# A change to a kernel

A Trainium2 kernel in raw Bass. Each change is traced through the code before it is run; then its result is given, and at the end why.

## The inputs

From the reference program:

~~~python
D_MODEL = 2048
BATCH = 1
SEQ = 256
DEPTH = 1
GRID_W = 64
CTX_LEN = 256
EPS = 1e-6
MLA_HEADS = 8
MLA_NOPE = 128
MLA_ROPE = 64
MLA_V = 128
MLA_Q_RANK = 512
MLA_KV_RANK = 512
MLA_SCALE = (MLA_NOPE + MLA_ROPE) ** -0.5
ROPE_BASE = 10000.0
NA_HEADS = 4
NA_HEAD_DIM = 128
NA_KH = 8
NA_KW = 16
NA_SCALE = NA_HEAD_DIM ** -0.5
FN_GROUPS = 4
FN_CH = 128
MLA_WIDTH = MLA_HEADS * MLA_V
NA_WIDTH = NA_HEADS * NA_HEAD_DIM
FN_WIDTH = FN_GROUPS * FN_CH
MIX_WIDTH = MLA_WIDTH + NA_WIDTH + FN_WIDTH
IN_SPLITS = (MLA_Q_RANK, MLA_KV_RANK, MLA_ROPE, NA_WIDTH, NA_WIDTH, NA_WIDTH, FN_WIDTH)
IN_COLS = sum(IN_SPLITS)
D_FF = 5632
CONV_W = 3
Q_BLOCK = 128
HEAD_DIM = 64
A_Q_HEADS = 16
A_KV_HEADS = 4
A_GROUP = A_Q_HEADS // A_KV_HEADS
WINDOW = 128
B_HEADS = 16
BLOCK = 128
D_FF_2 = ((8 * D_MODEL // 3 + 255) // 256) * 256
A_Q_W = A_Q_HEADS * HEAD_DIM
A_KV_W = A_KV_HEADS * HEAD_DIM
B_W = B_HEADS * HEAD_DIM
IN_WIDTH = sum(IN_SPLITS_2)
_drawn_inputs = setup_inputs
def setup_inputs(seed=0):
    out = dict(first_inputs(seed))
    for name, value in second_inputs(seed + 1).items():
        if name != "x":
            out[name + "_2"] = value
    return out
def setup_inputs(seed=0):
    import zlib
    import numpy as np
    out = dict(_drawn_inputs(seed))
    spreads = {}
    factors = {'g_attn': 7.577,
     'g_ffn': 3.292,
     'g_q': 8.0,
     'g_kv': 8.0,
     'na_rpb': 8.0,
     'conv_b': 4.058,
     'norm_mix_g_2': 5.144,
     'sink_logits_2': 17.777,
     'norm_ffn_g_2': 4.065,
     'norm_final_g_2': 7.653}
    for name, (base, spread) in spreads.items():
        noise = np.random.default_rng([zlib.crc32(name.encode()), seed]).standard_normal(out[name].shape)
        drawn = base * np.exp(spread * noise) if base else spread * noise
        out[name] = __import__('jax').numpy.asarray(drawn.astype(out[name].dtype))
    for name, factor in factors.items():
        out[name] = (out[name] * factor).astype(out[name].dtype)
    return out
~~~

## The kernel

This version passes the check below. Parts that the changes do not touch are left out, as marked.

~~~python
from contextlib import ExitStack
import numpy as np
import concourse.bass as bass
from concourse import mybir
F32 = mybir.dt.float32
F32R = mybir.dt.float32r
ALU = mybir.AluOpType
ACT = mybir.ActivationFunctionType
AX_X = mybir.AxisListType.X
P = 128
D = 2048
T = 256
KT = D // P
FF = 5632
FT = FF // P
R = 4
LEAD = R
CH = 1024
GW = 512
CPG = KT // 2
EPS = 1e-6
BIG = 1e30
MLA_H, NOPE, ROPE, VD, RANK = 8, 128, 64, 128, 512
RT = RANK // P
MLA_SCALE = (NOPE + ROPE) ** -0.5
NA_H, NA_ROWS, GRID_W, NA_KH, NA_KW = 4, 4, 64, 8, 16
# ... lines 27 to 36 left out
for _name, _n in (("c", KT), ("c_ctx", KT), ("b_mod", 6 * KT), ("g_attn", KT), ("g_ffn", KT),
                  ("g_q", RT), ("g_kv", RT), ("conv_w", 3 * 2 * FT), ("conv_b", 2 * FT),
                  ("g_final", KT), ("g_mix2", KT), ("g_ffn2", KT), ("g_final2", KT),
                  ("sink", 2 * A_H), ("eps", 1)):
# ... lines 41 to 47 left out
BASE = {}
N_CHUNKS = 0
for _s, _g, _n in STAGES:
    BASE[_s] = N_CHUNKS
# ... lines 52 to 54 left out
for _s, _k in (("ckv", 2), ("qn", 1), ("kn", 2), ("vn", 2), ("f", 1), ("ukv", 2)):
    for _i in range(CPG):
        EXTRA[BASE[_s] + _i] = _k
ATT_EXTRA = 16
for _i in range(R, 28):
# ... lines 60 to 63 left out
    for _ in range(EXTRA.get(_c, 0) + (ATT_EXTRA if _c == BASE["out"] + R - 1 else 0)):
# ... lines 65 to 69 left out
SUMS = {}
N_SUMS = 0
for _s, _n in (("cq", 4), ("ckv", 8), ("kr", 2), ("qn", 4), ("kn", 8), ("uq", 12), ("ukv", 16),
               ("out", 16), ("up", 88), ("down", 16), ("qa", 8), ("kva", 2), ("qkb", 16),
               ("gates", 32), ("bra", 16), ("brb", 16), ("out2", 16), ("up2", 88), ("down2", 16)):
    SUMS[_s] = N_SUMS
# ... lines 76 to 78 left out
for _s, _n in (("vn", 4), ("f", 2), ("ukv", 16), ("kva", 2), ("vb", 4)):
    ROWS[_s] = N_ROWS
    N_ROWS += _n
NORM = {}
# ... lines 83 to 90 stand in the diff
    f = np.float32
    n = ROPE // 4
    freqs = (f(10000.0) ** (-np.arange(n, dtype=f) / f(n))).astype(f)
    pos = np.arange(T)
# ... lines 95 to 129 left out
def two_blocks(nc, xT, ctxT, vecs_d, w_mod, w_in, w_uq, w_ukv, rpb, w_fnet, w_out, w_up, w_down,
               w_in2, w_bra, w_brb, w_out2, w_up2, w_down2,
               base_tab, rope_tab, dft_tab, na_mask, stick_tab, dist_tab, outT):
    ctx = ExitStack()
    with ctx:
        def sem(name):
            return ctx.enter_context(nc.semaphore(name))
        top = [-(-nc.sbuf_base // 32) * 32]
        def place(name, shape, dt=F32, at=None):
            size = 4 * int(np.prod(shape[1:]))
            if at is None:
                at = top[0]
                top[0] += -(-size // 32) * 32
            assert at + size <= nc.sbuf_usable_end, (name, at + size - nc.sbuf_usable_end)
            return nc.alloc_sbuf_tensor_at(name, shape, dt, offset=at), at
        raw, _ = place("raw", [P, R, CH])
        hi, _ = place("hi", [P, R, CH], F32R)
        lo, _ = place("lo", [P, R, CH], F32R)
        x, _ = place("x", [P, KT, T])
        pair, _ = place("pair", [P, KT, 2, T], F32R)
        tmp, tmp_at = place("tmp", [P, 4, T])
        base, _ = place("base", [P, 2 * P + 2])
        ident, ones, pick = base[:, 0:P], base[:, P:2 * P], base[0:4, 2 * P:2 * P + 2]
        vecs, _ = place("vecs", [P, NV])
        mod, _ = place("mod", [P, 2, 6 * KT])
        csil, _ = place("csil", [P, KT, 2])
        csplit, _ = place("csplit", [P, KT, 4], F32R)
        gain, _ = place("gain", [P, 3, KT])
        std, _ = place("std", [P, T])
        rinv, _ = place("rinv", [P, 2, T])
        small, _ = place("small", [P, 8 * 24])
        rope, rope_at = place("rope", [P, 2 * T + P])
        cos, sin, rot = rope[:, 0:T], rope[:, T:2 * T], rope[:, 2 * T:2 * T + P]
        reg = top[0]
        K1 = 1024
        ctxpair, _ = place("ctxpair", [P, KT, 2, T], F32R, reg)
        cq, _ = place("cq", [P, RT, T], at=reg + 32 * K1)
        mrows, _ = place("mrows", [P, 2, GW], at=reg + 32 * K1)
        ckv, _ = place("ckv", [P, RT, 2, T], at=reg + 36 * K1)
        cqn, _ = place("cqn", [P, RT, 2, T], F32R, reg + 44 * K1)
        ckvn, _ = place("ckvn", [P, 2, RT, 2, T], F32R, reg + 52 * K1)
        kre, _ = place("kre", [P, 2, T], at=reg + 68 * K1)
        kro, _ = place("kro", [P, 2, T], at=reg + 70 * K1)
        qn, _ = place("qn", [P, NA_H, T], at=reg + 72 * K1)
        kn, _ = place("kn", [P, NA_H, 2, T], at=reg + 76 * K1)
        vn, _ = place("vn", [P, 4, GW], at=reg + 84 * K1)
        f_sb, _ = place("f_sb", [P, 2, GW], at=reg + 92 * K1)
        ctx_x, _ = place("ctx_x", [P, KT, T], at=reg + 76 * K1)
        dft, _ = place("dft", [P, 4 * T + 2 * P], at=reg)
        wfn, _ = place("wfn", [P, FN_G, P], at=reg + 5 * K1)
        uv, _ = place("uv", [P, FN_G, 2 * T], at=reg + 7 * K1)
        spec, _ = place("spec", [P, FN_G, T], at=reg + 15 * K1)
        knope, _ = place("knope", [P, MLA_H, 2, T], at=reg)
        v_sb, _ = place("v_sb", [P, 4, MLA_H * VD], at=reg + 16 * K1)
        qnope, _ = place("qnope", [P, MLA_H, T], at=reg + 32 * K1)
        qrope, _ = place("qrope", [P, MLA_H // 2, T], at=reg + 40 * K1)
        prob, _ = place("prob", [P, 2, 2, 2 * T], at=reg + 44 * K1)
        probT, _ = place("probT", [P, 2, 4, T], at=reg + 52 * K1)
# ... lines 188 to 193 stand in the diff
        ka, _ = place("ka", [P, 2, T], at=reg + 8 * K1)
        va, _ = place("va", [P, 2, A_KV * HD], at=reg + 10 * K1)
        qkb, _ = place("qkb", [P, 2 * PAIRS, T], at=reg + 12 * K1)
        vb, _ = place("vb", [P, 2, B_H * HD], at=reg + 28 * K1)
        gates, _ = place("gates", [P, 2 * KT, T], at=reg + 36 * K1)
        W3 = 3 * P
        sa, _ = place("sa", [P, 2, 2, W3], at=reg + 68 * K1)
        saT, _ = place("saT", [P, 2, 2, W3], at=reg + 74 * K1)
        sp_, _ = place("sp_", [P, 2, 2, W3], at=reg + 80 * K1)
        zb, _ = place("zb", [P, 3, 2, W3], at=reg + 86 * K1)
        lnb, _ = place("lnb", [P, 2, W3], at=tmp_at)
        dist, _ = place("dist", [P, 2 * P], at=tmp_at + 3 * K1)
        stick, _ = place("stick", [P, 4 * P], at=rope_at)
        pair2, _ = place("pair2", [P, KT, 2, T], F32R, reg)
        ps = ctx.enter_context(nc.psum_tensor("ps", [P, 8, 512], F32))
        def vec(name, i=0, n=1, it=None, per=0):
            o = VEC[name][0] + i
            if it is None:
                return vecs[:, o:o + n]
            return vecs[:, bass.ds(it * per + o, n)]
# ... lines 214 to 216 left out
        mod_rows, mod_turned, hi_ready, lo_ready, weights_used = sem("mod_rows"), sem("mod_turned"), sem("hi_ready"), sem("lo_ready"), sem("weights_used")
        sums_ready, rows_copied = sem("sums_ready"), sem("rows_copied")
        csplit_hi, csplit_lo = sem("csplit_hi"), sem("csplit_lo")
        extra_used, mod_sum, late_mod, x_again = sem("extra_used"), sem("mod_sum"), sem("late_mod"), sem("x_again")
        silu_c, mod_ready, gain_ready = sem("silu_c"), sem("mod_ready"), sem("gain_ready")
        sq_ready, sq_used, std_ready, rinv_ready = sem("sq_ready"), sem("sq_used"), sem("std_ready"), sem("rinv_ready")
        scaled, norm_hi, norm_lo = sem("scaled"), sem("norm_hi"), sem("norm_lo")
# ... lines 224 to 229 left out
        exps, recips, probs = sem("exps"), sem("recips"), sem("probs")
        flipped, flips_copied, mixed = sem("flipped"), sem("flips_copied"), sem("mixed")
        bias_masked = sem("bias_masked")
        resid = sem("resid")
        centre, sides, silu_done, prod = sem("centre"), sem("sides"), sem("silu_done"), sem("prod")
        hid_hi, hid_lo = sem("hid_hi"), sem("hid_lo")
        tmp_read, qb_scaled, gated, merged = (sem("tmp_read"), sem("qb_scaled"),
                                                         sem("gated"), sem("merged"))
        m_hi, m_lo = sem("m_hi"), sem("m_lo")
        sw_scores, sw_biased, sw_max, sw_neg = sem("sw_scores"), sem("sw_biased"), sem("sw_max"), sem("sw_neg")
        sw_exps, sw_sum, sw_probs, sw_flip, sw_flipc = (sem("sw_exps"), sem("sw_sum"), sem("sw_probs"),
                                                       sem("sw_flip"), sem("sw_flipc"))
# ... lines 242 to 247 stand in the diff
        def slot(c):
            return position(c) % R
        def load(e, p, dst, src, it=None, per=0):
            prev = p - R
            if prev >= len(SEQ):
                e.wait_ge(lo_ready, plus(prev - N_EXTRA + 1, it, per))
            elif prev >= 0:
                kind, i = SEQ[prev]
                if kind == "weights":
                    e.wait_ge(lo_ready, plus(i + 1, it, per))
# ... lines 258 to 264 left out
        def pieces(c, *parts):
            r = raw[:, slot(c), :]
            ds = [p[:, c % R, :] for p in parts]
            if BASE["kr"] <= c < BASE["kr"] + 2:
                src = r[:, 0:CH // 2].rearrange("p (k n) -> p k n", n=ROPE)
                ds = [d.rearrange("p (k j n) -> p k j n", j=2, n=ROPE) for d in ds]
                return [[d[:, :, j] for d in ds] + [src] for j in range(2)]
            if BASE["uq"] <= c < BASE["ukv"]:
                n = 2 * 2 * (NOPE + ROPE)
                src = r[:, 0:n].rearrange("p (k m n) -> p k m n", k=2, m=2)
# ... lines 275 to 282 left out
        def split_hi(e, a, b, it=None, per=0):
            for c in range(a, min(b, N_CHUNKS)):
                e.wait_ge(landed[slot(c)], plus(16 * (position(c) // R + 1), it, 16 * per // R))
                if c >= R:
                    e.wait_ge(weights_used, plus(c - R + 1, it, per))
                for h, r in pieces(c, hi):
                    m = e.activation(h, r, ACT.Copy)
                m.then_inc(hi_ready, 1)
        def split_lo(e, a, b, it=None, per=0):
            for c in range(a, min(b, N_CHUNKS)):
                e.wait_ge(hi_ready, plus(c + 1, it, per))
                for l, h, r in pieces(c, lo, hi):
                    m = e.tensor_tensor(l, r, h.bitcast(F32), ALU.subtract)
                m.then_inc(lo_ready, 1)
                if EXTRA.get(c, 0):
                    i = SEQ[position(c) + 1][1]
                    accumulate(e, i, i + EXTRA[c])
# ... lines 300 to 332 left out
        def group(e, c0, n_chunks, kpc, w, jobs, it=None, per=0, need=None):
# ... lines 334 to 426 left out
        def _(e):
# ... lines 428 to 436 left out
            for r in range(NA_ROWS):
                a0 = NA_KH - 1 - r
                src = rpb[:, :, a0:a0 + NA_ROWS, :].rearrange("w h a c -> w h (a c)")
# ... lines 440 to 444 left out
        def squares(e, name, src, bank_free=None):
            t0, s0, idx, n = NORM[name]
            if name not in ("x", "ctx"):
                e.wait_ge(norm_lo, sum(NORM[q][3] for q in PAIRED if NORM[q][2] < idx))
            for s in range(n // 2):
                if s0 + s >= 2:
                    e.wait_ge(sq_used, s0 + s - 1)
                e.activation(tmp[:, 2 * ((s0 + s) % 2):2 * ((s0 + s) % 2) + 2, :], src(2 * s), ACT.Square)\
                    .then_inc(sq_ready, 1)
            e.wait_ge(sq_used, s0 + n // 2)
            if idx >= 1:
                e.wait_ge(rinv_ready, idx)
            e.activation(std[:], ps[:, STAT[name], 0:T], ACT.Sqrt, bias=vec("eps"), scale=1.0 / (n * P))\
                .then_inc(std_ready, 1)
        STAT = {"x": 2, "ctx": 3, "cq": 0, "ckv": 5, "ckvc": 6, "ffn": 0, "fin": 0, "mix2": 1, "ffn2": 0, "fin2": 0}
        def stats(e, name):
            t0, s0, idx, n = NORM[name]
            for s in range(n // 2):
                e.wait_ge(sq_ready, s0 + s + 1)
                for k in range(2):
# ... lines 465 to 470 stand in the diff
            e.reciprocal(rinv[:, slot, :], std[:]).then_inc(rinv_ready, 1)
            e.wait_ge(rinv_ready, idx + 1)
        def norm_scale(e, name, t, src, g, slot=0, out=None):
            n = NORM[name][0] + t
            if out is None:
                out = tmp[:, t % 4, :]
            e.scalar_tensor_tensor(out=out, in0=src, scalar=g, in1=rinv[:, slot, :], op0=ALU.mult, op1=ALU.mult)\
                .then_inc(scaled, 1)
        PAIRED = {}
        _n = 0
        for _s in ("x", "ctx", "cq", "ckv", "ckvc", "ffn", "mix2", "ffn2"):
# ... lines 482 to 489 left out
        def norm_lo_part(e, name, t, dst, shift=None):
            e.wait_ge(norm_hi, PAIRED[name] + t + 1)
            h = dst(t)[:, 0, :].bitcast(F32)
            if shift is None:
                e.tensor_tensor(dst(t)[:, 1, :], tmp[:, t % 4, :], h, ALU.subtract).then_inc(norm_lo, 1)
            else:
                e.scalar_tensor_tensor(out=dst(t)[:, 1, :], in0=tmp[:, t % 4, :], scalar=shift(t), in1=h,
                                       op0=ALU.add, op1=ALU.subtract).then_inc(norm_lo, 1)
        def norm_apply(e, name, src, g, dst, shift=None, slot=0, after=None):
            n = NORM[name][3]
            for t in range(n + 2):
                if t < n:
                    if t >= 4:
                        e.wait_ge(norm_lo, PAIRED[name] + t - 3)
                    norm_scale(e, name, t, src(t), g(t), slot)
                if t >= 2:
                    norm_lo_part(e, name, t - 2, dst, shift)
                if after is not None:
                    after(t)
        SH1, SC1, GT1, SH2, SC2, GT2 = (KT * i for i in range(6))
        def modv(which, off, t, n=1):
            return mod[:, which, off + t:off + t + n]
        SRC = {
            "x": (lambda t: x[:, t, :], lambda t: gain[:, 0, t:t + 1], lambda t: pair[:, t], lambda t: modv(0, SH1, t)),
            "ctx": (lambda t: ctx_x[:, t, :], lambda t: gain[:, 1, t:t + 1], lambda t: ctxpair[:, t],
                    lambda t: modv(1, SH1, t)),
            "cq": (lambda t: cq[:, t, :], lambda t: vec("g_q", t), lambda t: cqn[:, t], None),
            "ckv": (lambda t: ckv[:, t, 0, :], lambda t: vec("g_kv", t), lambda t: ckvn[:, 0, t], None),
# ... lines 518 to 522 left out
        def sq_src(v):
            return lambda t: v[:, t:t + 2, :]
        RES = {"out": 0, "down": 16, "out2": 32, "down2": 48}
        @block.scalar
        def _(e):
            e.wait_ge(s_vecs, 16)
            for v, name in enumerate(("c", "c_ctx")):
                e.activation(csil[:, :, v], vec(name, 0, KT), ACT.Silu).then_inc(silu_c, 1)
# ... lines 531 to 533 left out
            for g in range(8):
                split_hi(e, LEAD + g * CPG, LEAD + (g + 1) * CPG)
                e.wait_ge(weights_used, (g + 1) * CPG)
                if g >= 2:
                    e.wait_ge(mod_turned, g - 1)
# ... lines 539 to 548 stand in the diff
                split_hi(e, BASE["cq"] + LEAD + i, BASE["cq"] + LEAD + i + 1)
                for t in (2 * i, 2 * i + 1):
                    e.wait_ge(scaled, e_ctx + t + 1)
                    e.activation(ctxpair[:, t, 0, :], tmp[:, t % 4, :], ACT.Identity, bias=modv(1, SH1, t))\
                        .then_inc(norm_hi, 1)
            def upto(a, stage, n):
                b = BASE[stage] + n + LEAD
                split_hi(e, a, b)
                return b
            at = BASE["cq"] + LEAD + CPG
            at = upto(at, "ckv", CPG)
            e.wait_ge(sums_ready, SUMS["cq"] + 4)
# ... lines 561 to 591 left out
            for i in range(HEADS + 2):
# ... lines 593 to 601 left out
                if i < HEADS:
                    for t in range(2):
# ... lines 604 to 607 left out
                        src = ps[:, 2 * (i % 2) + t, :] if i < MLA_H else prob[:, i % 2, t, :]
                        e.activation(prob[:, i % 2, t, :], src, ACT.Exp, bias=small[:, 24 + n:25 + n],
                                     scale=MLA_SCALE if i < MLA_H else 1.0,
                                     accum_out=small[:, 48 + n:49 + n]).then_inc(exps, 1)
                if i >= 2:
                    h = i - 2
# ... lines 614 to 655 stand in the diff
                split_hi(e, b, b + CPG)
                for m in range(4):
                    e.wait_ge(sums_ready, SUMS["qa"] + 4 * g + m + 1)
                    e.activation(qa[:, 4 * g + m, :], tmp[:, m, :], ACT.Copy, scale=HD ** -0.5).then_inc(tmp_read, 1)
            b = BASE["kva"] + LEAD
            split_hi(e, b, b + CPG)
            e.wait_ge(weights_used, BASE["kva"] + CPG)
# ... lines 663 to 685 left out
            for i in range(PAIRS + 2):
# ... lines 687 to 703 left out
                if i < PAIRS:
# ... lines 705 to 707 left out
                    for h in range(2):
                        for b_ in range(2):
                            q = slice(0, P) if b_ == 0 else slice(P, W3)
                            k = 2 * h + b_
                            e.activation(sa[:, i % 2, h, q], sa[:, i % 2, h, q], ACT.Exp,
                                         bias=small[:, 136 + k:137 + k],
# ... lines 714 to 723 left out
            for g in range(4):
                b = BASE["brb"] + g * 4 + LEAD
                split_hi(e, b, b + 4)
                for m in range(4):
# ... lines 728 to 755 stand in the diff
                                vec("b_mod", o, 4).unsqueeze(1).to_broadcast([P, 2, 4]), ALU.add)\
                    .then_inc(mod_ready, 1)
                if g == 3:
# ... lines 759 to 765 left out
            src, g_, dst, shift = SRC["x"]
            norm_apply(e, "x", src, g_, dst, shift)
            src, g_, dst, shift = SRC["ctx"]
# ... lines 769 to 775 left out
            def upto(a, stage, n):
                b = BASE[stage] + n + LEAD
                split_lo(e, a, b)
                return b
            def sum_out(bank, out):
                e.tensor_reduce(out, ps[:, bank, :].rearrange("p (s t) -> p t s", s=2), AX_X, ALU.add)\
                    .then_inc(sums_ready, 1)
# ... lines 783 to 853 left out
            for i in range(HEADS + 2):
# ... lines 855 to 887 left out
                if i < HEADS:
                    for t in range(2):
# ... lines 890 to 894 left out
                        e.tensor_scalar(pb, pb, small[:, 72 + n:73 + n], None, ALU.mult).then_inc(probs, 1)
                if i < 8:
                    accumulate(e, 80 + 2 * i, 82 + 2 * i)
            late_bias(e, 2, 8, 12, 2)
            e.wait_ge(late_mod, 2)
# ... lines 900 to 907 stand in the diff
                        gv = None if gt is None else modv(0, gt, t)
                    else:
                        xt = x[:, bass.ds(it * per_t + t, 1), :].rearrange("p a t -> p (a t)")
                        gv = None if gt is None else mod[:, 0, bass.ds(it * per_t + gt + t, 1)]
# ... lines 912 to 986 stand in the diff
                e.wait_ge(weights_used, BASE["qa"] + (g + 1) * CPG)
                if g:
                    e.wait_ge(tmp_read, 4)
# ... lines 990 to 993 left out
            e.wait_ge(weights_used, BASE["kva"] + CPG)
# ... lines 995 to 1073 left out
            for br, stage in enumerate(("bra", "brb")):
                for g in range(4):
# ... lines 1076 to 1082 left out
                    for m in range(4):
                        t = 16 * br + 4 * g + m
                        e.wait_ge(sums_ready, SUMS[stage] + 4 * g + m + 1)
                        e.tensor_tensor(gates[:, t, :], gates[:, t, :], tmp[:, m, :], ALU.mult).then_inc(gated, 1)
                    if br:
                        for m in range(4):
                            t = 4 * g + m
                            e.wait_ge(gated, 16 + t + 1)
                            e.tensor_tensor(gates[:, t, :], gates[:, t, :], gates[:, 16 + t, :], ALU.add)\
                                .then_inc(merged, 1)
                        for m in range(4):
                            t = 4 * g + m
# ... lines 1095 to 1113 stand in the diff
        @block.tensor
        def _(e):
            e.wait_ge(s_tabs, 32)
# ... lines 1117 to 1125 left out
            for g in range(8):
# ... lines 1127 to 1129 left out
                def between(kt):
                    if kt == 0 and g >= 2:
                        e.wait_ge(mod_rows, g - 1)
                    if kt == 8 and g >= 1:
# ... lines 1134 to 1142 stand in the diff
                    for m in range(n):
                        for bk, act in zip(banks, acts):
                            r = features(e, bk + m, whi[:, m * P:(m + 1) * P], wlo[:, m * P:(m + 1) * P], act(kt),
                                         first, last)
                    return r
                return jobs
# ... lines 1149 to 1152 left out
            def normed(name):
                return lambda kt: e.wait_ge(norm_lo, PAIRED[name] + kt + 1)
# ... lines 1155 to 1278 left out
            e.wait_ge(o_lo, FN_G + HEADS)
            e.wait_ge(late_mod, 2)
            for g in range(4):
                if g >= 2:
# ... lines 1283 to 1290 stand in the diff
                e.wait_ge(norm_lo, PAIRED[name] + KT)
                with e.Fori(0, 11) as j:
                    for g in range(2):
                        e.wait_ge(sums_ready, plus(SUMS[s_up] - 4 + 4 * g, j, 8))
                        group(e, BASE[s_up] + g * CPG, CPG, 2, GW, wide([4 * g], [px]), j, 2 * CPG)
                e.wait_ge(hid_lo, 44 * (n_ffn + 1))
                with e.Fori(0, 2) as j:
                    for g in range(2):
                        e.wait_ge(sums_ready, plus(SUMS[s_down] - 4 + 4 * g, j, 8))
                        group(e, BASE[s_down] + g * FT // 2, FT // 2, 2, GW,
# ... lines 1301 to 1308 stand in the diff
            e.wait_ge(sums_ready, SUMS["qa"] + 4)
            def kva_jobs(kt, whi, wlo, first, last):
                for m in range(2):
# ... lines 1312 to 1317 left out
            e.wait_ge(sums_ready, SUMS["kva"] + 2)
# ... lines 1319 to 1406 left out
            for br, stage in enumerate(("bra", "brb")):
                for g in range(4):
                    if br or g >= 2:
                        e.wait_ge(sums_ready, SUMS[stage] + 4 * (g - 1))
                    group(e, BASE[stage] + 4 * g, 4, 2, GW, wide([4 * (g % 2)], [lambda kt: pair[:, 8 * br + kt]]))
            e.wait_ge(m_lo, KT)
            with e.Fori(0, 2) as j:
# ... lines 1414 to 1423 stand in the diff
def toeplitz(rpb):
    wide = np.zeros(rpb.shape[:2] + (2 * GRID_W - 1,), rpb.dtype)
    o = GRID_W - NA_KW
# ... lines 1427 to 1473 left out
~~~

## The check

Each version is built for the chip and then run in the instruction-level simulator with its race detector on. The run must end, and the outputs must be finite and agree with the reference within bounds. A version can fail by a data race, a semaphore race, a deadlock, NaN or inf, wrong values, a read of memory that it has not written, or a refusal by the build. The simulator fills memory that was never written with NaN and refuses most reads of bytes that still belong to an earlier tile.

## Change 1, to the kernel above

~~~diff
--- before.py
+++ after.py
@@ -83,8 +83,8 @@
 _t = 0
 for _i, (_s, _n) in enumerate((("x", KT), ("ctx", KT), ("cq", RT), ("ckv", RT), ("ckvc", RT),
                                ("ffn", KT), ("fin", KT), ("mix2", KT), ("ffn2", KT), ("fin2", KT))):
-    NORM[_s] = (_t, _t // 2, _i, _n)
-    _t += _n
+    NORM[_s] = (_t, {"cq": 0, "ckv": RT // 2, "ckvc": RT}.get(_s), _i, _n)
+    _t += 0 if _s == "fin" else _n
 def plus(base, it, per):
     return base if it is None else it * per + base
 def host_tables():
@@ -188,6 +188,8 @@
         bias, _ = place("bias", [P, NA_H, 2, T], at=reg + 60 * K1)
         late, _ = place("late", [P, 4, GW], at=reg + 80 * K1)
         hid, _ = place("hid", [P, FT, 2, T], F32R, reg)
+        sq_acc, _ = place("sq_acc", [P, 2, 2, T], at=reg + 88 * K1)
+        sq_slot, _ = place("sq_slot", [P, 2, 2, T], at=reg + 92 * K1)
         gate, _ = place("gate", [P, 4, T], at=reg + 88 * K1)
         val, _ = place("val", [P, 4, T], at=reg + 92 * K1)
         qa, _ = place("qa", [P, PAIRS, T], at=reg)
@@ -242,6 +244,8 @@
         sb_z, sb_zb, sb_ln, sb_sp, sb_suffix, sb_d, sb_a = (sem("sb_z"), sem("sb_zb"), sem("sb_ln"), sem("sb_sp"),
                                                            sem("sb_suffix"), sem("sb_d"), sem("sb_a"))
         sb_step = sem("sb_step")
+        sq_piece, sq_added, sq_sum, mix_ms, x_between = (sem("sq_piece"), sem("sq_added"), sem("sq_sum"), sem("mix_ms"),
+                                                         sem("x_between"))
         mixed2, o2_hi, o2_lo = sem("mixed2"), sem("o2_hi"), sem("o2_lo")
         stored = sem("stored")
         block = ctx.enter_context(nc.Block())
@@ -465,6 +469,34 @@
                     last = e.matmul(ps[:, STAT[name], 0:T], ones, tmp[:, 2 * ((s0 + s) % 2) + k, :],
                                     start=(s == 0 and k == 0), stop=(s == n // 2 - 1 and k == 1))
                 last.then_inc(sq_used, 1)
+        SQ = {"x": 0, "ctx": 8, "ffn": 16, "fin": 24, "ffn2": 40, "fin2": 48}
+        def square(e, n, src, scale=None):
+            if n >= 2:
+                e.wait_ge(sq_added, n - 1)
+            if scale is None:
+                e.activation(sq_slot[:, n % 2], src, ACT.Square).then_inc(sq_piece, 1)
+            else:
+                e.activation(sq_slot[:, n % 2, 0], src[:, 0], ACT.Square, scale=scale[:, 0:1])
+                e.activation(sq_slot[:, n % 2, 1], src[:, 1], ACT.Square, scale=scale[:, 1:2]).then_inc(sq_piece, 1)
+        def add_square(e, n, acc, first, apart=1):
+            e.wait_ge(sq_piece, n + 1)
+            if first:
+                e.tensor_copy(acc, sq_slot[:, n % 2]).then_inc(sq_added, 1)
+            else:
+                e.wait_ge(sq_added, n + 1 - apart)
+                e.tensor_tensor(acc, acc, sq_slot[:, n % 2], ALU.add).then_inc(sq_added, 1)
+        def sum_squares(e, n, acc, bank):
+            e.wait_ge(sq_added, n)
+            for k in range(2):
+                m = e.matmul(ps[:, bank, 0:T], ones, acc[:, k, :], start=(k == 0), stop=(k == 1))
+            m.then_inc(sq_sum, 1)
+        def root(e, name):
+            t0, s0, idx, n = NORM[name]
+            e.wait_ge(sq_sum, {"x": 1, "ctx": 2, "ffn": 3, "fin": 4, "ffn2": 6, "fin2": 7}[name])
+            if idx >= 1:
+                e.wait_ge(rinv_ready, idx)
+            e.activation(std[:], ps[:, STAT[name], 0:T], ACT.Sqrt, bias=vec("eps"), scale=1.0 / (n * P))\
+                .then_inc(std_ready, 1)
         def inv_rms(e, name, slot=0):
             idx = NORM[name][2]
             e.wait_ge(std_ready, idx + 1)
@@ -539,10 +571,14 @@
                 e.activation(mrows[0:4, g % 2, :], ps[0:4, g % 2, :], ACT.Copy).then_inc(mod_rows, 1)
                 if g == 0:
                     e.wait_ge(s_x, 16)
-                    squares(e, "x", sq_src(x))
+                    for s in range(8):
+                        square(e, SQ["x"] + s, x[:, 2 * s:2 * s + 2, :])
+                    root(e, "x")
                 if g == 2:
                     e.wait_ge(s_ctx, 16)
-                    squares(e, "ctx", sq_src(ctx_x))
+                    for s in range(8):
+                        square(e, SQ["ctx"] + s, ctx_x[:, 2 * s:2 * s + 2, :])
+                    root(e, "ctx")
             norm_hi_part(e, "x", SRC["x"][2], SRC["x"][3])
             e_ctx = NORM["ctx"][0]
             for i in range(CPG):
@@ -614,42 +650,69 @@
                     e.wait_ge(mixed, h + 1)
                     e.activation(pair[:, h, 0, :], ps[:, 6 + h % 2, 0:T], ACT.Copy).then_inc(o_hi, 1)
             for g in range(4):
-                at = upto(at, "out", (g + 1) * CPG)
-            e.wait_ge(resid, RES["out"] + 16)
-            e.wait_ge(mod_sum, 3)
-            squares(e, "ffn", sq_src(x))
+                at = upto(at, "out", min((g + 1) * CPG + CPG, 4 * CPG))
+                for i in range(2):
+                    e.wait_ge(resid, RES["out"] + 4 * g + 2 * i + 2)
+                    square(e, SQ["ffn"] + 2 * g + i, x[:, 4 * g + 2 * i:4 * g + 2 * i + 2, :])
+            root(e, "ffn")
             norm_hi_part(e, "ffn", SRC["ffn"][2], SRC["ffn"][3])
             def ffn(s_up, s_down, n_ffn, conv):
                 b = BASE[s_up]
+                split_hi(e, b + LEAD, b + LEAD + CPG)
                 with e.Fori(0, 11) as j:
-                    def tile_acts(group, buf):
-                        for m in range(4):
-                            e.wait_ge(sums_ready, plus(SUMS[s_up] + 4 * group + m + 1, j, 8))
-                            if conv:
-                                e.activation(buf[:, m, :], tmp[:, m, :], ACT.Identity,
-                                             bias=vec("conv_b", FT * group + m, 1, j, 4),
-                                             scale=vec("conv_w", 2 * FT + FT * group + m, 1, j, 4)).then_inc(centre, 1)
-                            elif group == 0:
-                                e.activation(gate[:, m, :], tmp[:, m, :], ACT.Silu).then_inc(silu_done, 1)
-                    split_hi(e, b + LEAD, b + LEAD + CPG, j, 2 * CPG)
-                    tile_acts(0, gate)
-                    if conv:
-                        for m in range(4):
-                            e.wait_ge(sides, plus(2 * m + 2, j, 16))
-                            e.activation(gate[:, m, :], gate[:, m, :], ACT.Silu).then_inc(silu_done, 1)
-                    split_hi(e, b + LEAD + CPG, b + LEAD + 2 * CPG, j, 2 * CPG)
-                    tile_acts(1, val)
-                    for m in range(4):
+                    def centre_tap(group, buf, m):
+                        e.activation(buf[:, m, :], tmp[:, m, :], ACT.Identity,
+                                     bias=vec("conv_b", FT * group + m, 1, j, 4),
+                                     scale=vec("conv_w", 2 * FT + FT * group + m, 1, j, 4)).then_inc(centre, 1)
+                    def hidden(m):
                         e.wait_ge(prod, plus(44 * n_ffn + m + 1, j, 4))
                         e.activation(hid[:, bass.ds(j * 4 + m, 1), 0, :].rearrange("p a t -> p (a t)"), val[:, m, :],
                                      ACT.Copy).then_inc(hid_hi, 1)
-                b = BASE[s_down] + LEAD
-                split_hi(e, b, b + 2 * FT)
+                    for m in range(4):
+                        c = b + LEAD + CPG + 2 * m
+                        split_hi(e, c, c + 2, j, 2 * CPG)
+                        e.wait_ge(sums_ready, plus(SUMS[s_up] + m + 1, j, 8))
+                        if conv:
+                            centre_tap(0, gate, m)
+                        else:
+                            e.activation(gate[:, m, :], tmp[:, m, :], ACT.Silu).then_inc(silu_done, 1)
+                    for m in range(4):
+                        c = b + LEAD + 2 * CPG + 2 * m
+                        split_hi(e, c, c + 2, j, 2 * CPG)
+                        if conv:
+                            e.wait_ge(sides, plus(2 * m + 2, j, 16))
+                            e.activation(gate[:, m, :], gate[:, m, :], ACT.Silu).then_inc(silu_done, 1)
+                            e.wait_ge(sums_ready, plus(SUMS[s_up] + 4 + m + 1, j, 8))
+                            centre_tap(1, val, m)
+                        if m >= 2:
+                            hidden(m - 2)
+                    hidden(2)
+                    hidden(3)
+            def resid_squares(stage, g, n):
+                for i in range(2):
+                    e.wait_ge(resid, RES[stage] + 4 * g + 2 * i + 2)
+                    square(e, n + 2 * g + i, x[:, 4 * g + 2 * i:4 * g + 2 * i + 2, :])
+            def down_splits(stage, norm):
+                at = BASE[stage] + LEAD + CPG
+                end = BASE[stage] + 4 * (FT // 2) + LEAD
+                for g in range(4):
+                    e_g = BASE[stage] + (g + 1) * (FT // 2) + LEAD
+                    to = min(e_g + CPG, end)
+                    split_hi(e, at, to)
+                    at = to
+                    if norm != "fin":
+                        resid_squares(stage, g, SQ[norm] )
+                        continue
+                    for i in range(2):
+                        e.wait_ge(resid, RES[stage] + 4 * g + 2 * i + 2)
+                        t = 4 * g + 2 * i
+                        square(e, SQ[norm] + 2 * (2 * g + i), x[:, t:t + 2, :])
+                        square(e, SQ[norm] + 2 * (2 * g + i) + 1, x[:, t:t + 2, :], vec("g_final", t, 2))
             ffn("up", "down", 0, True)
-            e.wait_ge(resid, RES["down"] + 16)
-            squares(e, "fin", sq_src(x))
-            e.wait_ge(scaled, NORM["fin"][0] + KT)
-            squares(e, "mix2", sq_src(x))
+            down_splits("down", "fin")
+            root(e, "fin")
+            e.wait_ge(mix_ms, 2)
+            e.activation(std[:], rinv[:, 1, :], ACT.Sqrt, bias=vec("eps")).then_inc(std_ready, 1)
             norm_hi_part(e, "mix2", SRC["mix2"][2])
             for g in range(2):
                 b = BASE["qa"] + g * CPG + LEAD
@@ -728,28 +791,31 @@
                     t = 4 * g + m
                     e.wait_ge(merged, t + 1)
                     e.activation(pair2[:, t, 0, :], gates[:, t, :], ACT.Copy).then_inc(m_hi, 1)
-            b = BASE["out2"] + LEAD
-            with e.Fori(0, 2) as j:
-                split_hi(e, b, b + 2 * CPG, j, 2 * CPG)
-            e.wait_ge(resid, RES["out2"] + 16)
-            squares(e, "ffn2", sq_src(x))
+            at = BASE["out2"] + LEAD
+            for g in range(4):
+                at = upto(at, "out2", min((g + 2) * CPG, 4 * CPG))
+                resid_squares("out2", g, SQ["ffn2"])
+            root(e, "ffn2")
             norm_hi_part(e, "ffn2", SRC["ffn2"][2])
             ffn("up2", "down2", 1, False)
-            e.wait_ge(resid, RES["down2"] + 16)
-            squares(e, "fin2", sq_src(x))
+            down_splits("down2", "fin2")
+            root(e, "fin2")
         @block.vector
         def _(e):
             e.wait_ge(s_vecs, 16)
             e.wait_ge(csplit_hi, 1)
             e.tensor_tensor(csplit[:, :, 2:4], csil[:], csplit[:, :, 0:2].bitcast(F32), ALU.subtract)\
                 .then_inc(csplit_lo, 1)
-            split_lo(e, 0, LEAD + 4)
+            split_lo(e, 0, LEAD)
             for g in range(8):
-                split_lo(e, LEAD + 4 + g * CPG, min(LEAD + 4 + (g + 1) * CPG, BASE["cq"] + LEAD))
-                if g == 1:
-                    inv_rms(e, "x", 0)
-                if g == 3:
-                    inv_rms(e, "ctx", 1)
+                split_lo(e, LEAD + g * CPG + (4 if g else 0), LEAD + (g + 1) * CPG)
+                if g in (0, 2):
+                    name = "x" if g == 0 else "ctx"
+                    for s in range(8):
+                        add_square(e, SQ[name] + s, tmp[:, 0:2, :], s == 0)
+                    inv_rms(e, name, g // 2)
+                if g < 7:
+                    split_lo(e, LEAD + (g + 1) * CPG, LEAD + (g + 1) * CPG + 4)
                 e.wait_ge(mod_turned, g + 1)
                 o = (KT + 4 * g) % (2 * KT)
                 e.tensor_tensor(mod[:, :, o:o + 4], ps[:, 4 + g % 2, 0:8].rearrange("p (m v) -> p v m", v=2),
@@ -900,8 +966,8 @@
             e.scalar_tensor_tensor(out=gain[:, 2, :], in0=mod[:, 0, SC2:SC2 + KT], scalar=1.0,
                                    in1=vec("g_ffn", 0, KT), op0=ALU.add, op1=ALU.mult).then_inc(gain_ready, 1)
             e.wait_ge(gain_ready, 3)
-            def residual(stage, g, gt, it=None, per_t=0, bank=None):
-                for m in range(4):
+            def residual(stage, g, gt, it=None, per_t=0, tiles=range(4)):
+                for m in tiles:
                     t = 4 * g + m
                     if it is None:
                         xt = x[:, t, :]
@@ -912,75 +978,114 @@
                     e.wait_ge(sums_ready, plus(SUMS[stage] + t + 1, it, per_t))
                     e.scalar_tensor_tensor(out=xt, in0=tmp[:, m, :], scalar=1.0 if gv is None else gv, in1=xt,
                                            op0=ALU.mult, op1=ALU.add).then_inc(resid, 1)
-            for g in range(4):
-                at = upto(at, "out", (g + 1) * CPG)
-                e.wait_ge(weights_used, BASE["out"] + (g + 1) * CPG)
-                for m in range(4):
-                    sum_out(4 * (g % 2) + m, tmp[:, m, :])
-                if g == 0:
-                    e.wait_ge(x_again, 16)
-                residual("out", g, GT1)
+            def onto_x(at, stage, size, gt, end, squared):
+                b = BASE[stage]
+                for g in range(4):
+                    split_lo(e, at, b + (g + 1) * size + LEAD)
+                    at = max(at, b + (g + 1) * size + LEAD)
+                    e.wait_ge(weights_used, b + (g + 1) * size)
+                    if stage == "out" and g == 0:
+                        e.wait_ge(x_again, 16)
+                    for m in range(4):
+                        if g:
+                            e.wait_ge(resid, RES[stage] + 4 * (g - 1) + m + 1)
+                        sum_out(4 * (g % 2) + m, tmp[:, m, :])
+                        if m:
+                            residual(stage, g, gt, tiles=[m - 1])
+                        split_lo(e, at, min(at + 2, end))
+                        at = min(at + 2, end)
+                    residual(stage, g, gt, tiles=[3])
+                    squared(g)
+                return at
+            def squared(name):
+                def add(g):
+                    for i in range(2):
+                        add_square(e, SQ[name] + 2 * g + i, sq_acc[:, 0], g == 0 and i == 0)
+                return add
+            at = onto_x(at, "out", CPG, GT1, BASE["up"] + LEAD, squared("ffn"))
             late_bias(e, 3, 12, 16, 2)
             e.wait_ge(late_mod, 3)
-            e.wait_ge(resid, RES["out"] + 16)
             inv_rms(e, "ffn")
             norm_apply(e, "ffn", *SRC["ffn"])
-            def ffn(s_up, s_down, n_ffn, conv, gt):
+            def ffn(s_up, s_down, n_ffn, conv, gt, then):
                 b, u = BASE[s_up], SUMS[s_up]
+                split_lo(e, b + LEAD, b + LEAD + CPG)
                 with e.Fori(0, 11) as j:
-                    def taps(group, buf, first):
-                        for m in range(4):
-                            e.wait_ge(centre, plus(4 * group + m + 1, j, 8))
-                            e.scalar_tensor_tensor(out=buf[:, m, 1:T], in0=tmp[:, m, 0:T - 1],
-                                                   scalar=vec("conv_w", FT * group + m, 1, j, 4),
-                                                   in1=buf[:, m, 1:T], op0=ALU.mult, op1=ALU.add).then_inc(sides, 1)
-                            e.wait_ge(sides, plus(first + 2 * m + 1, j, 16))
-                            e.scalar_tensor_tensor(out=buf[:, m, 0:T - 1], in0=tmp[:, m, 1:T],
-                                                   scalar=vec("conv_w", 4 * FT + FT * group + m, 1, j, 4),
-                                                   in1=buf[:, m, 0:T - 1], op0=ALU.mult, op1=ALU.add)\
-                                .then_inc(sides, 1)
-                    split_lo(e, b + LEAD, b + LEAD + CPG, j, 2 * CPG)
-                    e.wait_ge(weights_used, plus(b + CPG, j, 2 * CPG))
-                    for m in range(4):
-                        sum_out(m, tmp[:, m, :])
-                    if conv:
-                        taps(0, gate, 0)
-                    split_lo(e, b + LEAD + CPG, b + LEAD + 2 * CPG, j, 2 * CPG)
-                    e.wait_ge(weights_used, plus(b + 2 * CPG, j, 2 * CPG))
-                    if conv:
-                        e.wait_ge(silu_done, plus(4, j, 4))
-                    else:
-                        e.wait_ge(silu_done, plus(44 * n_ffn + 4, j, 4))
-                    for m in range(4):
-                        sum_out(4 + m, tmp[:, m, :])
-                    if conv:
-                        taps(1, val, 8)
-                        e.wait_ge(sides, plus(16, j, 16))
-                    else:
-                        e.wait_ge(sums_ready, plus(u + 8, j, 8))
-                    for m in range(4):
+                    def taps(group, buf, m):
+                        e.wait_ge(centre, plus(4 * group + m + 1, j, 8))
+                        e.scalar_tensor_tensor(out=buf[:, m, 1:T], in0=tmp[:, m, 0:T - 1],
+                                               scalar=vec("conv_w", FT * group + m, 1, j, 4),
+                                               in1=buf[:, m, 1:T], op0=ALU.mult, op1=ALU.add).then_inc(sides, 1)
+                        e.wait_ge(sides, plus(8 * group + 2 * m + 1, j, 16))
+                        e.scalar_tensor_tensor(out=buf[:, m, 0:T - 1], in0=tmp[:, m, 1:T],
+                                               scalar=vec("conv_w", 4 * FT + FT * group + m, 1, j, 4),
+                                               in1=buf[:, m, 0:T - 1], op0=ALU.mult, op1=ALU.add)\
+                            .then_inc(sides, 1)
+                    def product(m):
+                        if conv:
+                            taps(1, val, m)
+                            e.wait_ge(sides, plus(8 + 2 * m + 2, j, 16))
+                            e.wait_ge(silu_done, plus(m + 1, j, 4))
+                        else:
+                            e.wait_ge(sums_ready, plus(u + 4 + m + 1, j, 8))
                         e.tensor_tensor(val[:, m, :], val[:, m, :] if conv else tmp[:, m, :], gate[:, m, :],
                                         ALU.mult).then_inc(prod, 1)
-                    for m in range(4):
+                    def hidden_low(m):
                         e.wait_ge(hid_hi, plus(44 * n_ffn + m + 1, j, 4))
                         hv = hid[:, bass.ds(j * 4 + m, 1), :, :].rearrange("p a s t -> p (a s) t")
                         e.tensor_tensor(hv[:, 1, :], val[:, m, :], hv[:, 0, :].bitcast(F32), ALU.subtract)\
                             .then_inc(hid_lo, 1)
-                b = BASE[s_down]
-                for g in range(4):
-                    split_lo(e, b + LEAD + g * FT // 2, b + LEAD + (g + 1) * FT // 2)
-                    e.wait_ge(weights_used, b + (g + 1) * FT // 2)
+                    e.wait_ge(weights_used, plus(b + CPG, j, 2 * CPG))
                     for m in range(4):
-                        sum_out(4 * (g % 2) + m, tmp[:, m, :])
-                    residual(s_down, g, gt)
-            ffn("up", "down", 0, True, GT2)
-            e.wait_ge(resid, RES["down"] + 16)
+                        sum_out(m, tmp[:, m, :])
+                        if conv and m:
+                            taps(0, gate, m - 1)
+                        c = b + LEAD + CPG + 2 * m
+                        split_lo(e, c, c + 2, j, 2 * CPG)
+                    if conv:
+                        taps(0, gate, 3)
+                        e.wait_ge(sides, plus(8, j, 16))
+                    e.wait_ge(weights_used, plus(b + 2 * CPG, j, 2 * CPG))
+                    for m in range(4):
+                        if not conv:
+                            e.wait_ge(silu_done, plus(44 * n_ffn + m + 1, j, 4))
+                        sum_out(4 + m, tmp[:, m, :])
+                        if m:
+                            product(m - 1)
+                        if m == 3:
+                            hidden_low(0)
+                        c = b + LEAD + 2 * CPG + 2 * m
+                        split_lo(e, c, c + 2, j, 2 * CPG)
+                    product(3)
+                    for m in (1, 2, 3):
+                        hidden_low(m)
+                onto_x(BASE[s_down] + LEAD + CPG, s_down, FT // 2, gt, BASE[s_down] + 4 * (FT // 2) + LEAD, then)
+            def squared_twice(g):
+                for i in range(4):
+                    add_square(e, SQ["fin"] + 4 * g + i, sq_acc[:, i % 2], g == 0 and i < 2, 2)
+            ffn("up", "down", 0, True, GT2, squared_twice)
             inv_rms(e, "fin")
-            for t in range(KT):
-                norm_scale(e, "fin", t, x[:, t, :], vec("g_final", t), out=x[:, t, :])
-            e.wait_ge(scaled, NORM["fin"][0] + KT)
-            inv_rms(e, "mix2")
-            norm_apply(e, "mix2", SRC["mix2"][0], SRC["mix2"][1], SRC["mix2"][2])
+            e.tensor_tensor(rinv[:, 1, :], rinv[:, 0, :], rinv[:, 0, :], ALU.mult).then_inc(mix_ms, 1)
+            e.wait_ge(mix_ms, 1)
+            e.wait_ge(sq_sum, 5)
+            e.scalar_tensor_tensor(out=rinv[:, 1, :], in0=ps[:, STAT["mix2"], 0:T], scalar=1.0 / D, in1=rinv[:, 1, :],
+                                   op0=ALU.mult, op1=ALU.mult).then_inc(mix_ms, 1)
+            def block1_out(t):
+                e.scalar_tensor_tensor(out=x[:, t, :], in0=x[:, t, :], scalar=vec("g_final", t), in1=rinv[:, 0, :],
+                                       op0=ALU.mult, op1=ALU.mult).then_inc(x_between, 1)
+            for t in range(4):
+                block1_out(t)
+            inv_rms(e, "mix2", 1)
+            for t in range(KT + 2):
+                if t + 4 < KT:
+                    block1_out(t + 4)
+                if t < KT:
+                    if t >= 4:
+                        e.wait_ge(norm_lo, PAIRED["mix2"] + t - 3)
+                    e.wait_ge(x_between, t + 1)
+                    norm_scale(e, "mix2", t, x[:, t, :], vec("g_mix2", t), 1)
+                if t >= 2:
+                    norm_lo_part(e, "mix2", t - 2, SRC["mix2"][2])
             for g in range(2):
                 b = BASE["qa"] + g * CPG + LEAD
                 split_lo(e, b, b + CPG)
@@ -1095,19 +1200,10 @@
                             e.wait_ge(m_hi, t + 1)
                             e.tensor_tensor(pair2[:, t, 1, :], gates[:, t, :], pair2[:, t, 0, :].bitcast(F32),
                                             ALU.subtract).then_inc(m_lo, 1)
-            b = BASE["out2"]
-            with e.Fori(0, 2) as j:
-                for g in range(2):
-                    split_lo(e, b + LEAD + g * CPG, b + LEAD + (g + 1) * CPG, j, 2 * CPG)
-                    e.wait_ge(weights_used, plus(b + (g + 1) * CPG, j, 2 * CPG))
-                    for m in range(4):
-                        sum_out(4 * g + m, tmp[:, m, :])
-                    residual("out2", g, None, j, 8)
-            e.wait_ge(resid, RES["out2"] + 16)
+            onto_x(BASE["out2"] + LEAD, "out2", CPG, None, BASE["up2"] + LEAD, squared("ffn2"))
             inv_rms(e, "ffn2")
             norm_apply(e, "ffn2", SRC["ffn2"][0], SRC["ffn2"][1], SRC["ffn2"][2])
-            ffn("up2", "down2", 1, False, None)
-            e.wait_ge(resid, RES["down2"] + 16)
+            ffn("up2", "down2", 1, False, None, squared("fin2"))
             inv_rms(e, "fin2")
             for t in range(KT):
                 norm_scale(e, "fin2", t, x[:, t, :], vec("g_final2", t), out=x[:, t, :])
@@ -1134,9 +1230,9 @@
                         turn_mod(g - 1)
                 group(e, g * CPG, CPG, 2, GW, mod_jobs, need=between)
                 if g == 0:
-                    stats(e, "x")
+                    sum_squares(e, 8, tmp[:, 0:2, :], STAT["x"])
                 if g == 2:
-                    stats(e, "ctx")
+                    sum_squares(e, 16, tmp[:, 0:2, :], STAT["ctx"])
             turn_mod(7)
             def wide(banks, acts, n=4):
                 def jobs(kt, whi, wlo, first, last):
@@ -1283,8 +1379,7 @@
                     e.wait_ge(sums_ready, SUMS["out"] + 4 * (g - 1))
                 group(e, BASE["out"] + g * CPG, CPG, 2, GW, wide([4 * (g % 2)], [px]))
             late_sums(e, 12, 16, 2)
-            e.wait_ge(sums_ready, SUMS["out"] + 16)
-            stats(e, "ffn")
+            sum_squares(e, 24, sq_acc[:, 0], STAT["ffn"])
             e.wait_ge(late_mod, 3)
             def ffn(s_up, s_down, n_ffn, name, stat_no):
                 e.wait_ge(std_ready, stat_no)
@@ -1301,8 +1396,8 @@
                               wide([4 * g], [lambda kt: hid[:, kt]]), j, FT)
                 e.wait_ge(sums_ready, SUMS[s_down] + 16)
             ffn("up", "down", 0, "ffn", NORM["ffn"][2] + 1)
-            stats(e, "fin")
-            stats(e, "mix2")
+            sum_squares(e, 40, sq_acc[:, 0], STAT["fin"])
+            sum_squares(e, 40, sq_acc[:, 1], STAT["mix2"])
             e.wait_ge(norm_lo, PAIRED["mix2"] + KT)
             for g in range(2):
                 group(e, BASE["qa"] + g * CPG, CPG, 2, GW, wide([4 * g], [px]))
@@ -1414,10 +1509,9 @@
                 for g in range(2):
                     e.wait_ge(sums_ready, plus(SUMS["out2"] - 4 + 4 * g, j, 8))
                     group(e, BASE["out2"] + g * CPG, CPG, 2, GW, wide([4 * g], [lambda kt: pair2[:, kt]]), j, 2 * CPG)
-            e.wait_ge(sums_ready, SUMS["out2"] + 16)
-            stats(e, "ffn2")
+            sum_squares(e, 48, sq_acc[:, 0], STAT["ffn2"])
             ffn("up2", "down2", 1, "ffn2", NORM["ffn2"][2] + 1)
-            stats(e, "fin2")
+            sum_squares(e, 56, sq_acc[:, 0], STAT["fin2"])
 _ORDER = ("xT", "ctxT", "vecs", "w_mod", "w_in", "w_uq", "w_ukv", "rpb", "w_fnet", "w_out", "w_up", "w_down",
           "w_in2", "w_bra", "w_brb", "w_out2", "w_up2", "w_down2",
           "base_tab", "rope_tab", "dft_tab", "na_mask", "stick_tab", "dist_tab")
~~~

### Trace

1. Hunks in order.
   - NORM: square offsets kept only for cq/ckv/ckvc (0, 2, 4); "fin" adds nothing to the `scaled` count.
   - New `sq_acc` at reg+88K and `sq_slot` at reg+92K, 4 KiB each, over `gate`/`val`.
   - Five semaphores: `sq_piece`, `sq_added`, `sq_sum`, `mix_ms`, `x_between`.
   - Helpers `square`, `add_square`, `sum_squares`, `root`.
   - Scalar: x/ctx squares; out look-ahead; the ffn loop interleaved with splits shifted 8 chunks ahead; `down_splits`; mix2 root from `rinv[:, 1]`; out2 unrolled.
   - Vector: split_lo order in the mod stage; `onto_x`; ffn loop; fin/mix2 scaling.
   - Tensor: `stats` replaced by `sum_squares` for x, ctx, ffn, fin, mix2, ffn2, fin2 (banks 2, 3, 0, 0, 1, 0, 0).

2. Space and overlap. `sq_slot` ends at reg+96K, as `val` does. `ctx_x` is 76K..92K, so slots at 92K miss it, and x/ctx accumulate in `tmp[:, 0:2, :]`. `hid` is 44*2*256*4 = 90112 bytes and ends at 88K; `late` ends at 88K. No live overlap shows.

3. Square ring. `square(n)` waits `sq_added` n-1, meaning add n-2 has released slot n%2. `add_square` waits `sq_piece` n+1. For fin, scalar uses 24+4g+2i and the next number; vector uses 24+4g+i with accumulator i%2, and `apart=2` waits n-1, the previous add on that accumulator. Even pieces are plain and odd ones carry g_final. The `sum_squares` thresholds are 8, 16, 24, 40, 40, 48, 56, and `sq_sum` is read at 1, 2, 3, 4, 5, 6, 7. All agree.

4. Mod stage at g=0. Vector splits 0..3, then 4..11; hi of chunk 11 waits `weights_used` 8, which group 0 gives. Squares, `sum_squares` and root follow, then chunks 12..15, whose hi waits at most 12. `mod_turned` 1 comes at kt 8 of group 1, at chunk 12, whose lo vector makes before it waits `mod_turned` 1. At g=2, chunks 24..27 wait at most 24, which is group 2, and lo is done to 23. Nothing is stuck here.

5. Scaled counts: ffn 44, fin 60 (no increments), mix2 60, ffn2 76, fin2 92. Fin no longer calls `norm_scale`, so the numbers hold. For cq, s0 = 0 drops a `sq_used` wait, but `squares` still waits `norm_lo` for x and ctx, which covers tmp.

6. The removed `mod_sum` 3 wait on scalar. Squares now write `sq_slot`, not `tmp`. The shift from `mod` is read after `scaled`, which vector raises after `late_mod` 3. The body of `late_sums` is left out; no printed line puts it in 88K..96K.

7. Out stage. Scalar at g=0 splits up to out+20; chunk out+19 waits `weights_used` out+16. Group 1 needs lo to out+15, and vector reaches that inside its m loop at g=0. At g=2 the limit is out+36, and its last chunk waits out+32, group 3, which needs `sums_ready` out+8, already given. The limit `BASE["up"] + LEAD` stops before any hi needs an up chunk consumed. That cap matters because up cannot start until the norm is finished.

8. The ffn loop has no such cap. What is the last iteration's reach? Before the loop scalar splits b+4..b+11. Trip j=0 splits b+12..b+19 in the first m loop and b+20..b+27 in the second:
   `c = b + LEAD + 2 * CPG + 2 * m` and `split_hi(e, c, c + 2, j, 2 * CPG)`.
   Chunk b+20 waits `weights_used` b+17: one chunk of the next group 0. Tensor's next group waits `SUMS-4+8(j+1)`, the group 0 sums of this trip, already made. So j=0 runs. A middle trip, j=5, is the same with 80 added.

9. Other waits for j=0. Vector's `taps(0, gate, m-1)` needs centre m, raised by scalar after the sum. In the second half, `product(0)` needs `centre` 5, `silu_done` 1 and `sides` 10; `hidden_low(0)` at m=3 needs `hid_hi` 1, raised at scalar m=2. There is no cycle within a middle trip.

10. Last trip, j=10. Up has 11*16 = 176 chunks, and `down_splits` starts at `BASE[stage] + LEAD + CPG`, which fits the loop having ended at down+11. So b+176 is down+0. Scalar's second m loop at m=0 takes c = b+20+160 = b+180 = down+4. Its wait is `plus(c - R + 1, j, 16)` = b+177, so tensor must have consumed down+0.
    Tensor first executes `e.wait_ge(hid_lo, 44 * (n_ffn + 1))`, 44 for the first block. After its up groups `weights_used` stands at b+176.

11. Can `hid_lo` reach 44 without scalar passing that wait? After j=9 it is 40. The remaining four come from `hidden_low(0..3)` at j=10. They need `hid_hi` from `hidden(m)`, later on scalar's stream; they also need `product(0)`, whose `taps(1, val, 0)` waits `centre` 80+5. That `centre_tap(1, val, 0)` stands after `split_hi(down+4)` on scalar. Vector has its own `split_lo` of down+4 waiting on `hi_ready` too. So scalar waits on tensor, tensor on vector's `hid_lo`, and vector on scalar.

12. Is the old reach different? Its loop ended at b+20 exclusive, so the last chunk at j=10 was down+3, waiting b+176, which the up groups give. The new reach is eight chunks further, and its first one already needs b+177. Nothing else printed increments `weights_used` for down+0 before `hid_lo`, and the wait value does not depend on timing.

13. Remaining places. Mix2: `rinv[:, 1]` is built behind `mix_ms` 1 and `sq_sum` 5, with one PSUM input; scalar reads it after `mix_ms` 2, and the final reciprocal waits `std_ready` 8. `block1_out` reads `rinv[:, 0]`, and `x_between` guards each tile. The down stage by itself keeps hi and lo aligned to b+22(g+1)+12, capped at its end. The second ffn repeats the step 10 cycle with 88.

14. Weighing. Everything before the first ffn's last trip closes. At j=10 a three-engine cycle holds on every schedule, before any output exists. The forecast is a hang in the first feed-forward.

Verdict before the run: it deadlocks (chance of passing: 4 in 100).

### Result

The version failed with a data race.

~~~text
PsumBankConflict: PSUM bank conflict (core 0): PE WRITE(ps) and the earlier DVE READ(ps) both use PSUM bank 2, partitions 0-31, and nothing orders them: the earlier instruction is DVE instruction #783 and engine PE is only synchronized with DVE instructions through #782.
Prior Instruction I-6864 : DVE TensorReduce wait:S[resid]>=7 out=[dt.float32@tmp_54_set+512:[[1024, 128], [1, 256]]] in=[dt.float32@ps_set+1024:[[4096, 128], [1, 256], [256, 2]]] op=AluOpType.add axis=AxisListType.X  update:S[sums_ready]++1
Current Instruction I-12195 :  PE Matmult wait:S[extra_used]>=256 out=[dt.float32@ps_set+1024:[[4096, 128], [1, 1]]] in=[dt.float32@base_55_set+128:[[258, 128], [1, 1]], dt.float32@late_89_set:[[2048, 128], [1, 128]]] start_tensor_calc=True stop_tensor_calc=True tile_size=(128, 128) tile_position=(0, 0) 
~~~

## Trying a fix

PE's matmul from `late`, in `late_sums(e, 12, 16, 2)`, writes bank 2. DVE instruction 783 reads that bank. Its wait, `resid` 7 = 4*(g-1)+m+1, makes it the `sum_out` of group 2, m=2. Group 3 waits only for out+8. Formerly the lo of chunk out+31 was made after group 2's sums, and that ordered the read. `onto_x` now makes it at m=1 of group 2, one step too early. The missing order is `sums_ready` out+12; a wait before `late_sums` supplies it without removing the look-ahead. The hang of steps 10 to 12 lies behind this fault: chunk down+4 is split inside the last trip. The last trip can therefore leave down+4 to down+11 to the down stage, on both engines. Both feed-forwards share these lines.

~~~diff
--- before.py
+++ after.py
@@ -660,5 +660,5 @@
                 b = BASE[s_up]
                 split_hi(e, b + LEAD, b + LEAD + CPG)
-                with e.Fori(0, 11) as j:
+                def trip(j, last):
                     def centre_tap(group, buf, m):
                         e.activation(buf[:, m, :], tmp[:, m, :], ACT.Identity,
@@ -679,5 +679,6 @@
                     for m in range(4):
                         c = b + LEAD + 2 * CPG + 2 * m
-                        split_hi(e, c, c + 2, j, 2 * CPG)
+                        if not last:
+                            split_hi(e, c, c + 2, j, 2 * CPG)
                         if conv:
                             e.wait_ge(sides, plus(2 * m + 2, j, 16))
@@ -689,4 +690,7 @@
                     hidden(2)
                     hidden(3)
+                with e.Fori(0, 10) as j:
+                    trip(j, False)
+                trip(10, True)
             def resid_squares(stage, g, n):
                 for i in range(2):
@@ -694,5 +698,5 @@
                     square(e, n + 2 * g + i, x[:, 4 * g + 2 * i:4 * g + 2 * i + 2, :])
             def down_splits(stage, norm):
-                at = BASE[stage] + LEAD + CPG
+                at = BASE[stage] + LEAD
                 end = BASE[stage] + 4 * (FT // 2) + LEAD
                 for g in range(4):
@@ -1011,5 +1015,5 @@
                 b, u = BASE[s_up], SUMS[s_up]
                 split_lo(e, b + LEAD, b + LEAD + CPG)
-                with e.Fori(0, 11) as j:
+                def trip(j, last):
                     def taps(group, buf, m):
                         e.wait_ge(centre, plus(4 * group + m + 1, j, 8))
@@ -1056,9 +1060,13 @@
                             hidden_low(0)
                         c = b + LEAD + 2 * CPG + 2 * m
-                        split_lo(e, c, c + 2, j, 2 * CPG)
+                        if not last:
+                            split_lo(e, c, c + 2, j, 2 * CPG)
                     product(3)
                     for m in (1, 2, 3):
                         hidden_low(m)
-                onto_x(BASE[s_down] + LEAD + CPG, s_down, FT // 2, gt, BASE[s_down] + 4 * (FT // 2) + LEAD, then)
+                with e.Fori(0, 10) as j:
+                    trip(j, False)
+                trip(10, True)
+                onto_x(BASE[s_down] + LEAD, s_down, FT // 2, gt, BASE[s_down] + 4 * (FT // 2) + LEAD, then)
             def squared_twice(g):
                 for i in range(4):
@@ -1379,4 +1387,5 @@
                     e.wait_ge(sums_ready, SUMS["out"] + 4 * (g - 1))
                 group(e, BASE["out"] + g * CPG, CPG, 2, GW, wide([4 * (g % 2)], [px]))
+            e.wait_ge(sums_ready, SUMS["out"] + 12)
             late_sums(e, 12, 16, 2)
             sum_squares(e, 24, sq_acc[:, 0], STAT["ffn"])
~~~

DVE reaches out+12 with chunks that group 3 has already released, so the new wait closes no cycle. The last trip ends at down+3, whose wait the up groups meet; `hid_lo` 44 then lets the down groups start. Chunk counts stay contiguous. The risks are `bass.ds` taking the plain integer 10 and a further race in left-out code that the first message hid. The printed orders and thresholds otherwise agree, so a pass is likelier than not. Chance of passing: 77 in 100.

The patched version passed the check.

The pass shows that the race is gone and that the plain integer 10 is accepted; no chip run was made. It does not show the hang by itself, because both repairs were made in one try and no run met it. The patch cures the race, though out+11 would do: out+12 also waits for bank 3. The last trip gives up splitting down+4 to down+11 under its second half. Putting `late_sums` in bank 2 leans on left-out lines beside the message. The wait of `group` for the low halves is left out too; the message, which has PE synchronized with DVE through #782, agrees with it.

## Why change 1 failed

The rule is that a PE write to a PSUM bank must be ordered after the earlier DVE read of it. A low-half wait on the weights gives that order only while the split stands behind the read in DVE's stream. Before the change, `upto(at, "out", (g + 1) * CPG)` put out+28 to out+35 behind all of group 2's sums, and group 3 needs out+31. Group 3 itself writes banks 4 to 7, so its own wait had no need to cover group 2.

The second rule comes from the code and from the trace; no run shows it. A split that stands ahead of results in its engine's stream must not need a chunk that PE consumes only after it has waited for those results.

A chip could be harmed by the race. The Trainium skill's page "PSUM — Partial Sum Buffer" says that two engines on one bank and quadrant at once raise `PSUM_COLLISION` and can corrupt reads, and here nothing orders them.

The trace in hindsight. Step 7 followed `split_lo(e, at, min(at + 2, end))` only for deadlock and never asked which bank reuse the later splits had protected. Step 6 looked at `late_sums` only for SBUF bytes. Step 14 declared that everything before the first feed-forward's last trip closes, although the unordered bank 2 write comes earlier.

The printed call `late_sums(e, 12, 16, 2)` follows group 3. Taking its last argument as a bank, and setting it beside `ps[:, bank, :]` in `sum_out`, raises the question; the g = 3 wait of + 8 beside a sum that raises + 11, with out+31 now split ahead of that sum, answers it.

The cycle of steps 10 to 12 recounts correctly: down+4 needs `weights_used` b+177, while PE stands at `hid_lo` 44 and the last trip's four increments cannot come. The race ended the run before that point. The patched version removes the cycle by leaving down+4 to down+11 to the down stage on both engines, and it then ran to the end.

To carry over. When a change moves weight splits ahead of PSUM reads on the vector queue, recheck each later PE write to those banks: a `lo_ready` wait that used to imply the reads were done may no longer imply it.
